# A change to a kernel

A Trainium2 kernel in Tile for eight cores. Each change is traced through the code before it is run; then its result is given, and at the end why.

## The inputs

From the reference program:

~~~python
D_MODEL = 1024
BATCH = 1
SEQ = 128
DEPTH = 2
DEC_BATCH = 1
DEC_SEQ = 256
PAST_LEN = 128
GRID_W = 64
N_MIXERS = 2
N_CONV_LAYERS = (DEPTH + 1) // 2
N_DN_LAYERS = DEPTH // 2
D_FF = 2816
CONV_WIDTH = 31
DN_HEADS = 8
DN_DK = 128
DN_DV = 128
DN_QK = DN_HEADS * DN_DK
DN_VD = DN_HEADS * DN_DV
DN_PROJ = 2 * DN_QK + 2 * DN_VD + 4 * DN_HEADS
DN_SHORT_CONV = 3
DN_CHUNK = 64
N_MOD = 9
DEEPNORM_ALPHA = (2.0 * DEPTH) ** 0.25
DEEPNORM_BETA = (8.0 * DEPTH) ** -0.25
LN_EPS = 1e-5
kernel_name = "hybrid_conv_deltanet_flow_step"
_drawn_inputs = setup_float32
def setup_float32(seed: int = 0) -> dict:
    key = jax.random.key(0)
    ks = jax.random.split(key, 32)
    f32 = jnp.float32
    nrm = lambda i, shape, s: jax.random.normal(ks[i], shape, f32) * s
    d = D_MODEL
    dt = jnp.exp(jax.random.uniform(ks[24], (N_DN_LAYERS, 2, DN_HEADS), f32, np.log(1e-3), np.log(1e-1)))
    return {
        "x_prompt": nrm(0, (BATCH, SEQ, d), 1.0),
        "x_sample": nrm(1, (DEC_BATCH, DEC_SEQ, d), 1.0),
        "state_delta": nrm(2, (DEC_BATCH, N_DN_LAYERS, 2, DN_HEADS, DN_DK, DN_DV), 0.3),
        "c": nrm(3, (DEC_BATCH, d), 1.0),
        "c_ctx": nrm(4, (d,), 1.0),
        "w_mod": nrm(5, (DEPTH, d, N_MOD * d), 0.5 * d ** -0.5),
        "b_mod": nrm(6, (DEPTH, N_MOD * d), 0.02),
        "ln_g": 1.0 + nrm(7, (DEPTH, 3, d), 0.02),
        "ln_b": nrm(8, (DEPTH, 3, d), 0.02),
        "ffn_w_in": nrm(9, (DEPTH, 2, d, 2 * D_FF), d ** -0.5),
        "ffn_w_out": nrm(10, (DEPTH, 2, D_FF, d), DEEPNORM_BETA * D_FF ** -0.5),
        "cv_w1": nrm(11, (N_CONV_LAYERS, d, 2 * d), d ** -0.5),
        "cv_b1": nrm(12, (N_CONV_LAYERS, 2 * d), 0.02),
        "cv_dw": nrm(13, (N_CONV_LAYERS, CONV_WIDTH, d), CONV_WIDTH ** -0.5),
        "cv_dwb": nrm(14, (N_CONV_LAYERS, d), 0.02),
        "cv_ln_g": 1.0 + nrm(15, (N_CONV_LAYERS, d), 0.02),
        "cv_ln_b": nrm(16, (N_CONV_LAYERS, d), 0.02),
        "cv_w2": nrm(17, (N_CONV_LAYERS, d, d), DEEPNORM_BETA * d ** -0.5),
        "cv_b2": nrm(18, (N_CONV_LAYERS, d), 0.02),
        "dn_w_in": nrm(19, (N_DN_LAYERS, d, DN_PROJ), d ** -0.5),
        "dn_conv": nrm(20, (N_DN_LAYERS, DN_SHORT_CONV, 2 * DN_QK + DN_VD), DN_SHORT_CONV ** -0.5),
        "dn_a_log": jnp.log(jax.random.uniform(ks[21], (N_DN_LAYERS, 2, DN_HEADS), f32, 1.0, 16.0)),
        "dn_dt_bias": jnp.log(jnp.expm1(dt)),
        "dn_norm_g": 1.0 + nrm(22, (N_DN_LAYERS, DN_DV), 0.02),
        "dn_w_out": nrm(23, (N_DN_LAYERS, DN_VD, d), DEEPNORM_BETA * DN_VD ** -0.5),
    }
def setup_float32(seed=0):
    import zlib
    import numpy as np
    out = dict(_drawn_inputs(seed))
    spreads = {}
    factors = {'cv_b1': 8.0,
     'cv_dwb': 8.0,
     'cv_ln_g': 31.196,
     'cv_ln_b': 30.938,
     'cv_b2': 8.0,
     'dn_norm_g': 58.929}
    for name, (base, spread) in spreads.items():
        noise = np.random.default_rng([zlib.crc32(name.encode()), seed]).standard_normal(out[name].shape)
        drawn = base * np.exp(spread * noise) if base else spread * noise
        out[name] = __import__('jax').numpy.asarray(drawn.astype(out[name].dtype))
    for name, factor in factors.items():
        out[name] = (out[name] * factor).astype(out[name].dtype)
    return out
def setup_inputs():
    return {k: jnp.asarray(v).astype(jnp.bfloat16) for k, v in setup_float32(0).items()}
~~~

## The kernel

This version passes the check below. Parts that the changes do not touch are left out, as marked.

~~~python
import concourse.bass as bass
import concourse.tile as tile
from concourse import mybir
BF = mybir.dt.bfloat16
F32 = mybir.dt.float32
I32 = mybir.dt.int32
AF = mybir.ActivationFunctionType
ALU = mybir.AluOpType
A8 = ("core_a", "core_b", "hbm")
GROUPS = [list(range(8))]
ALPHA = 4.0 ** 0.25
EPS = 1e-5
KT = [(0, 128), (128, 128), (256, 96)]
def input_shard_spec():
    return {
        "x_prompt": (None, A8, None),
        "state_delta": (None, None, None, A8, None, None),
        "ffn_w_out": (None, None, A8, None),
        "cv_dw": (None, None, A8),
        "cv_dwb": (None, A8),
        "cv_w2": (None, A8, None),
        "dn_w_out": (None, A8, None),
    }
def kernel(tc, ins, outs):
# ... lines 25 to 30 left out
    with es:
        cp = es.enter_context(tc.tile_pool(name="const", bufs=1))
        wp = es.enter_context(tc.tile_pool(name="wts", bufs=1))
        ap = es.enter_context(tc.tile_pool(name="act", bufs=1))
        sp = es.enter_context(tc.tile_pool(name="small", bufs=4))
        wm_es = contextlib.ExitStack()
        wmp = wm_es.enter_context(tc.tile_pool(name="wm", bufs=1))
        ps_ff = es.enter_context(tc.tile_pool(name="psff", bufs=2, space=bass.MemoryType.PSUM))
        ps_wo = es.enter_context(tc.tile_pool(name="pswo", bufs=2, space=bass.MemoryType.PSUM))
        ps_rd = es.enter_context(tc.tile_pool(name="psrd", bufs=2, space=bass.MemoryType.PSUM))
        ps_dn = es.enter_context(tc.tile_pool(name="psdn", bufs=2, space=bass.MemoryType.PSUM))
        V, S, G, T = nc.vector, nc.scalar, nc.gpsimd, nc.tensor
        def tt(out, a, b, op, eng=None):
            return (eng or V).tensor_tensor(out=out, in0=a, in1=b, op=op)
        def mul(out, a, b, eng=None):
            return tt(out, a, b, ALU.mult, eng)
        def add(out, a, b, eng=None):
            return tt(out, a, b, ALU.add, eng)
        def ts(out, a, s1, op0, s2=None, op1=None, eng=None):
            kw = dict(out=out, in0=a, scalar1=s1, scalar2=s2, op0=op0)
            if op1 is not None:
                kw["op1"] = op1
            return (eng or V).tensor_scalar(**kw)
        def stt(out, a, s, b, op0, op1):
            return V.scalar_tensor_tensor(out=out, in0=a, scalar=s, in1=b, op0=op0, op1=op1)
        def rsqrt(v, n, tag):
            y = sp.tile([128, n], F32, name="rs_y" + tag, tag="rs_y" + tag, bufs=2)
            a = sp.tile([128, n], F32, name="rs_a" + tag, tag="rs_a" + tag)
            ts(y[:].bitcast(I32), v.bitcast(I32), -0.5, ALU.mult, 1597463007.0, ALU.add)
            for _ in range(2):
                mul(a[:], y[:], y[:])
                stt(a[:], a[:], -0.5, v, ALU.mult, ALU.mult)
                stt(y[:], a[:], 1.5, y[:], ALU.add, ALU.mult)
            return y
        def rsqrt_act(v, n, tag):
            y = sp.tile([128, n], F32, name="ra" + tag, tag="ra" + tag, bufs=2)
            tc.add_manual_dep(S.activation(y[:], v, AF.Ln).ins, loads[-1], NOSYNC, reason="table set")
            S.activation(y[:], y[:], AF.Exp, scale=-0.5)
            return y
        loads = []
        def load_tables(name):
            i = S.preload_act_table_set(name)
            tc.keep_in_program_order(i)
            loads.append(i.ins.name)
        LNEXP, TANH = "natural_log_exp_and_others", "exp_and_others"
        ln11 = []
        ones_f = cp.tile([128, 128], F32, name="ones_f")
        G.memset(ones_f[:], 1.0)
        idf = cp.tile([128, 128], F32, name="idf")
        G.affine_select(out=idf[:], in_=ones_f[:], pattern=[[-1, 128]], compare_op=ALU.is_equal, fill=0.0,
                        base=0, channel_multiplier=1)
        idb = cp.tile([128, 128], BF, name="idb")
        G.tensor_copy(out=idb[:], in_=idf[:])
        ones_b = cp.tile([128, 128], BF, name="ones_b")
        V.memset(ones_b[:], 1.0)
        r1024 = cp.tile([8, 1], F32, name="r1024")
        V.memset(r1024[:], 1.0 / 1024.0)
        warm = cp.tile([128, 1], F32, name="warm")
        onesd = cp.tile([128, 128], BF, name="onesd")
        V.memset(onesd[:], 1.0 / 1024.0)
        tri = cp.tile([128, 2, 128], F32, name="tri")
        negm = cp.tile([128, 2, 128], F32, name="negm")
        zero_f = cp.tile([128, 128], F32, name="zero_f")
# ... lines 94 to 98 left out
        blk = cp.tile([128, 128], BF, name="blk")
        t8 = cp.tile([128, 8, 16], F32, name="t8")
# ... lines 101 to 104 left out
        n2i = cp.tile([128, 128], BF, name="n2i")
        ts(n2i[:], idf[:], -2.0, ALU.mult)
        nid = cp.tile([128, 128], BF, name="nid")
        tt(nid[:], ones_b[:], idb[:], ALU.subtract)
        qks = cp.tile([128, 4], F32, name="qks")
# ... lines 110 to 112 left out
        def rows_tile(name, parts, eng=None):
            n = sum(p[1] for p in parts)
            rt = cp.tile([n, 128], BF, name=name)
            o = 0
            for src, k in parts:
                (eng or S.dma_start)(out=rt[o:o + k, :], in_=src)
                o += k
            return rt, n
        def rows_T(name, rt, n):
            ps = ps_dn.tile([128, 128], BF, name="psT", tag="dn")
            T.transpose(ps[:, 0:n], rt[:], idb[0:n, 0:n])
            ct = cp.tile([128, n], F32, name=name + "T")
            V.tensor_copy(out=ct[:], in_=ps[:, 0:n])
            return ct
        SYNC = mybir.DependencyInfo(mybir.DependencyClass.Sync, mybir.DependencyReason.DATA)
        NOSYNC = mybir.DependencyInfo(mybir.DependencyClass.NoSync, mybir.DependencyReason.DATA)
        wq = []
        depth = [8]
        def wdma(out, in_):
            i = nc.sync.dma_start(out=out, in_=in_)
            if len(wq) >= depth[0]:
                tc.add_manual_dep(i.ins, wq[-depth[0]].ins.name, SYNC, reason="weight queue depth")
            wq.append(i)
        def kp(ap2):
            return ap2.rearrange("(k p) n -> p k n", p=128)
# ... lines 138 to 141 left out
        xr = cp.tile([48, 1024], BF, name="xr")
        S.dma_start(out=xr[0:16, :], in_=ins["x_prompt"][0])
        S.activation(warm[:], ones_f[:, 0:1], AF.Silu)
        wmA = wmp.tile([128, 8, 256], BF, name="wmA")
# ... lines 146 to 150 left out
        def ln_rows(l):
            return rows_tile("rows_l%d" % l, [
                (ins["b_mod"][l].rearrange("(r p) -> r p", p=128), 72),
                (ins["ln_g"][l].rearrange("s (r p) -> (s r) p", p=128), 24),
                (ins["ln_b"][l].rearrange("s (r p) -> (s r) p", p=128), 24),
            ], wdma)
# ... lines 157 to 159 left out
        def load_ffn_in(l, j):
            w = wp.tile([128, 8, 2, 352], BF, name="wi%d%d" % (l, j), tag="wi", bufs=2)
            v = ins["ffn_w_in"][l, j].rearrange("(k p) (h n) -> k p h n", p=128, h=2)
            for k in range(8):
                wdma(w[:, k], v[k][:, :, ds(pid * 352, 352)])
                if held:
                    o, i = held.pop(0)
                    nc.sync.dma_start(out=o, in_=i)
            return w
        def load_ffn_out(l, j):
            w = wp.tile([128, 3, 1024], BF, name="wo%d%d" % (l, j), tag="wo", bufs=2)
            for k, (o, n) in enumerate(KT):
                wdma(w[0:n, k, :], ins["ffn_w_out"][l, j][o:o + n])
            return w
        w_in, w_out = {}, {}
        w_in[0, 0] = load_ffn_in(0, 0)
        wmB = wmp.tile([128, 8, 384], BF, name="wmB")
# ... lines 177 to 179 left out
        r2 = cp.tile([23, 128], BF, name="rows_2")
# ... lines 181 to 189 left out
        wmD = wmp.tile([128, 8, 512], BF, name="wmD")
# ... lines 191 to 199 left out
        cw1 = wp.tile([128, 8, 2, 128], BF, name="cw1")
# ... lines 201 to 204 left out
        cw2 = wp.tile([128, 1, 1024], BF, name="cw2")
        wdma(cw2[:, 0, :], ins["cv_w2"][0])
        w_in[0, 1] = load_ffn_in(0, 1)
        w_out[0, 1] = load_ffn_out(0, 1)
        lnrows.append(ln_rows(1))
        depth[0] = 2
        wmC = wmp.tile([128, 8, 1152], BF, name="wmC")
# ... lines 212 to 215 left out
        dwi = wp.tile([128, 8, 4, 128], BF, name="dwi")
# ... lines 217 to 220 left out
        selin = wp.tile([128, 36, 8], BF, name="selin")
# ... lines 222 to 224 left out
        s0 = wp.tile([128, 2, 128], BF, name="s0")
        wdma(s0[:], ins["state_delta"][0, 0].rearrange("d h k v -> k (d h) v"))
        dwo = wp.tile([128, 1, 1024], BF, name="dwo")
        wdma(dwo[:, 0, :], ins["dn_w_out"][0])
        w_in[1, 1] = load_ffn_in(1, 1)
        w_out[1, 1] = load_ffn_out(1, 1)
        def allgather(dst, src, stream, pat="R p f -> S p R f"):
            with tc.collective(replica_groups=GROUPS, shared_outs=[dst], sems=1, stream=stream) as cc:
                (r,) = cc.sems
                inc = cc.remote_dma_broadcast_einops(dst, src, remote_sem=r, repeat=pat)
                cc.wait_inc(r, inc, acquire=[dst])
        def alltoall(dst, src, stream):
            with tc.collective(replica_groups=GROUPS, shared_outs=[dst], sems=1, stream=stream) as cc:
                (r,) = cc.sems
                inc = cc.remote_dma_broadcast_einops(dst, src, remote_sem=r, rearrange="R p S f -> S p R f")
                cc.wait_inc(r, inc, acquire=[dst])
        events = {}
        clock = [0.0]
        def signal(name, lat=0.0):
            events[name] = clock[0] + lat
        def drive(procs):
            live = [[ready, prio, k, g, None] for k, (g, ready, prio) in enumerate(procs)]
            while live:
                best = None
                for p in live:
                    if p[4] is not None:
                        if p[4] not in events:
                            continue
                        p[0] = max(p[0], events[p[4]])
                        p[4] = None
                    key = (max(p[0], clock[0]), p[1], p[2])
                    if best is None or key < best[0]:
                        best = (key, p)
                p = best[1]
                start = max(p[0], clock[0])
                clock[0] = start
                try:
                    out = next(p[3])
                except StopIteration:
                    live.remove(p)
                    continue
                if isinstance(out, str):
                    p[4] = out
                    continue
                dur, lat, p[1] = out[:3]
                clock[0] = start + dur
                p[0] = clock[0] + lat
        ET = mybir.EngineType
        es.enter_context(tc.manual_schedule(engines={ET.PE}))
        condT = rows_T("cond", rc, nrc)
        sc = cp.tile([128, 8, 2], BF, name="sc")
        S.activation(sc[:].rearrange("p k c -> p c k"), condT[:].rearrange("p (c k) -> p c k", c=2), AF.Silu)
        M = [cp.tile([128, 72, 2], F32, name="M%d" % l) for l in range(2)]
        lnT = {}
        def mod_mm(mine, cols, blocks):
            n = len(blocks)
            ps = ps_rd.tile([128, 2 * n], F32, name="psm", tag="rd")
            for i, j in enumerate(blocks):
                for k in range(8):
                    T.matmul(ps[:, 2 * i:2 * i + 2], lhsT=cols(j, k), rhs=sc[:, k, :], start=k == 0, stop=k == 7)
            V.tensor_copy(out=mine[:, 2 * blocks[0]:2 * blocks[0] + 2 * n], in_=ps[:])
        def mod_tiles(name, nblk):
            return (cp.tile([128, 2 * nblk], F32, name=name + "_m"), cp.tile([128, 8, 2 * nblk], F32, name=name + "_e"))
        def mod_add(l, lo, nblk, ev):
            bT = lnT[l][:, lo:lo + 8 * nblk]
            tc.keep_in_program_order(
                add(M[l][:, lo:lo + 8 * nblk, :], ev[:].rearrange("p r (j c) -> p (r j) c", c=2),
                    bT.unsqueeze(2).broadcast_to([128, 8 * nblk, 2])))
        def mslot(l, s):
            return M[l][:, 8 * s:8 * s + 8, :]
# ... lines 295 to 297 left out
        psx = ps_dn.tile([128, 8, 48], BF, name="psx", tag="dn")
        for k in range(8):
            T.transpose(psx[:, k, :], xr[:, k * 128:(k + 1) * 128], idb[0:48, 0:48])
        xT = cp.tile([128, 8, 48], F32, name="xT")
# ... lines 302 to 304 left out
        sl1 = cp.tile([128, 8, 2], F32, name="sl1")
        ts(sl1[:], mslot(0, 1), 1.0, ALU.add)
        CH = [1, 2, 0]
        COND = [0, 1, 1]
        def bc(t, j):
            return t[:, :, COND[j]:COND[j] + 1].broadcast_to([128, 8, 16])
        def v3(t):
            return t[:].rearrange("p (k t) -> p k t", k=8)
        xa, hs, hg = {}, {}, {}
        def gather_h(j):
            hg[j] = ap.tile([128, 8, 128], BF, name="hg%d" % j, bufs=2)
            allgather(hg[j][:], hs[j][:], "c%d" % j)
        def hk(j, k):
            return hg[j][:, :, k * 16:(k + 1) * 16]
        for j in CH:
            hs[j] = ap.tile([128, 128], BF, name="hs%d" % j, bufs=2)
            tmp = sp.tile([128, 128], F32, name="h0t", tag="h0t")
# ... lines 322 to 324 left out
        for j in CH:
            xa[j] = ap.tile([128, 128], F32, name="xa%d" % j, bufs=2)
            V.tensor_scalar(out=v3(xa[j]), in0=xT[:, :, 16 * j:16 * j + 16], scalar1=ALPHA, scalar2=None, op0=ALU.mult)
        diag = wp.tile([128, 31, 128], BF, name="diag")
        dwT = rows_T("rows_dw", rdw, nrdw)
        for k in range(31):
            i = ts(diag[:, k, :], idb[:], dwT[:, k:k + 1], ALU.mult)
            tc.add_manual_dep(i.ins, last_h.ins.name, NOSYNC, reason="after the first gathers")
        GA, C = {}, {}
        SQ, EV = {}, []
        R2 = {}
        def gate_const(l, s):
            g = cp.tile([128, 8, 2], F32, name="gate%d%d" % (l, s))
            f = 1.0 if s == 1 else (0.5 if l == 0 else 0.25)
            ts(g[:], mslot(l, 3 * s + 2), f, ALU.mult)
            GA[l, s] = g
        def ln_const(l, s):
# ... lines 342 to 345 left out
            if (l, s) == (1, 2):
                C[l, s] = (None, None, gx, bx)
                return
            nl, ns = (l, s + 1) if s < 2 else (l + 1, 0)
            g1 = cp.tile([128, 8, 2], F32, name="g1_%d%d" % (l, s))
            b1 = cp.tile([128, 8, 2], F32, name="b1_%d%d" % (l, s))
            ga = cp.tile([128, 8, 2], F32, name="ga_%d%d" % (l, s))
            ba = cp.tile([128, 8, 2], F32, name="ba_%d%d" % (l, s))
# ... lines 354 to 360 left out
        P_R = 0.0
        def pf(j):
            return 1.0 + 0.1 * CH.index(j)
        def residual_ln(j, yr, l, s):
            ps = ps_rd.tile([128, 128], F32, name="psrd", tag="rd")
            for r in range(8):
                T.matmul(ps[:], lhsT=idb[:], rhs=yr[:, r, :], start=r == 0, stop=r == 7 and (l, s) != (0, 1))
            if (l, s) == (0, 1):
                T.matmul(ps[:], lhsT=idb[:], rhs=R2["b2x"][:].rearrange("p k t -> p (k t)"), start=False, stop=True)
            r = ap.tile([128, 128], F32, name="r%d" % j)
            mul(v3(r), ps[:].rearrange("p (k t) -> p k t", k=8), bc(GA[l, s], j))
            add(r[:], r[:], xa[j][:])
            rs = ap.tile([128, 2, 128], BF, name="rs%d" % j)
            SQ[j] = S.activation(rs[:, 1, :], r[:], AF.Square)
            V.tensor_copy(out=rs[:, 0, :], in_=r[:])
            if (l, s) == (1, 2) and j == 0:
                keep_warm(7)
            if (l, s) == (1, 1):
                keep_warm(12 if j == 0 else 4, ps_dn, "dn")
            yield 0.5, 1.3, P_R, 0.6
            g1, b1, ga, ba = C[l, s]
            st = ps_rd.tile([128, 2, 16], F32, name="st", tag="rd")
            for k in range(8):
                T.matmul(st[:], lhsT=onesd[:], rhs=rs[:, :, k * 16:(k + 1) * 16], start=k == 0, stop=k == 7)
            if (l, s) == (1, 2) and j != 1:
                keep_warm(16)
            if (l, s) == (1, 1):
                keep_warm(7, ps_dn, "dn")
            m2 = sp.tile([128, 16], F32, name="m2", tag="m2")
            S.activation(m2[:], st[:, 0, :], AF.Square)
            xm = ap.tile([128, 128], F32, name="xm%d" % j)
            tt(v3(xm), v3(r), st[:, 0:1, :].broadcast_to([128, 8, 16]), ALU.subtract)
            v = sp.tile([128, 16], F32, name="var", tag="var")
            tt(v[:], st[:, 1, :], m2[:], ALU.subtract)
            ts(v[:], v[:], 0.0, ALU.max, EPS, ALU.add)
            x1 = ap.tile([128, 128], F32, name="x1%d" % j)
            x2 = ap.tile([128, 128], F32, name="x2%d" % j)
            by_act = (l, s) == (1, 1) or ((l, s) == (1, 2) and j != CH[0])
            y = (rsqrt_act if by_act else rsqrt)(v[:], 16, "l%d" % j)
            mul(v3(x1), v3(xm), bc(ga if g1 is None else g1, j))
            if (l, s) == (1, 1):
                ln11.append(j)
                if len(ln11) == 3:
                    load_tables(TANH)
            yb = y[:].unsqueeze(1).broadcast_to([128, 8, 16])
            mul(v3(x1), v3(x1), yb)
            if g1 is None:
                xo = ap.tile([128, 128], BF, name="xo%d" % j)
                add(v3(xo), v3(x1), bc(ba, j))
                hs[j] = xo
                yield 0.4, 3.4, P_R, 1.9
                return
            hs[j] = ap.tile([128, 128], BF, name="hs%d" % j, bufs=2)
            add(v3(hs[j]), v3(x1), bc(b1, j))
            yield 0.4, 2.8, P_R
            gather_h(j)
            mul(v3(x2), v3(xm), bc(ga, j), eng=G)
            mul(v3(x2), v3(x2), yb, eng=G)
            xa[j] = ap.tile([128, 128], F32, name="xa%d" % j, bufs=2)
            add(v3(xa[j]), v3(x2), bc(ba, j), eng=G)
            yield 0.0, 2.0, pf(j)
        def out_half(yp, parts, q):
            po = ps_wo.tile([128, 4, 128], F32, name="pswo", tag="wo")
            for b in range(4):
                blk = 4 * q + b
                for m, (w, a) in enumerate(parts):
                    T.matmul(po[:, b, :], lhsT=w[:, blk * 128:(blk + 1) * 128], rhs=a,
                             start=m == 0, stop=m == len(parts) - 1)
            dst = yp[:, :, 4 * q:4 * q + 4, :].rearrange("p s b t -> p b s t")
            src = po[:].rearrange("p b (s t) -> p b s t", s=8)
            EV.append(S.activation(dst, src, AF.Copy))
        YR = {}
        glu_mul = []
        def out_proj(j, parts):
            yp = ap.tile([128, 8, 8, 16], BF, name="yp%d" % j)
            d = 4 * len(parts) * 0.062
            out_half(yp, parts, 0)
            yield d, 0.0, P_R + 0.1
            out_half(yp, parts, 1)
            yr = ap.tile([128, 8, 128], BF, name="yr%d" % j)
            alltoall(yr[:], yp[:].rearrange("p s b t -> p s (b t)"), "c%d" % j)
            YR[j] = yr
            yield d, 2.8, P_R
        def ffn(j, l, jj):
            wi, wo = w_in[l, jj], w_out[l, jj]
            act = ap.tile([128, 3, 128], BF, name="act%d" % j)
            if (l, jj) == (0, 0) and j == CH[0]:
                acc = {}
                for m in range(3):
                    for h in range(2):
                        pool, tag = ((ps_ff, "ff"), (ps_wo, "wo"), (ps_dn, "dn"))[m]
                        acc[m, h] = pool.tile([128, 128], F32, name="psf%d%d" % (m, h), tag=tag)
                for k in range(8):
                    for m, (o, n) in enumerate(KT):
                        for h in range(2):
                            T.matmul(acc[m, h][0:n, :], lhsT=wi[:, k, h, o:o + n], rhs=hk(j, k), start=k == 0, stop=k == 7)
                for m, (o, n) in enumerate(KT):
                    sg = sp.tile([128, 128], F32, name="sg", tag="sg")
                    S.activation(sg[0:n, :], acc[m, 1][0:n, :], AF.Silu)
                    mul(act[0:n, m, :], acc[m, 0][0:n, :], sg[0:n, :])
                yield 4.5, 1.2, pf(j)
            for m, (o, n) in enumerate(KT if not ((l, jj) == (0, 0) and j == CH[0]) else []):
                ps = ps_ff.tile([128, 2, 128], F32, name="psff", tag="ff")
# ... lines 464 to 466 left out
                sg = sp.tile([128, 128], F32, name="sg", tag="sg")
                if l == 0:
                    S.activation(sg[0:n, :], ps[0:n, 1, :], AF.Silu)
                else:
                    S.activation(sg[0:n, :], ps[0:n, 1, :], AF.Tanh, scale=0.5)
                    if jj == 1 and j == CH[2] and m == 2:
                        load_tables(LNEXP)
                    i = stt(sg[0:n, :], sg[0:n, :], 1.0, ps[0:n, 1, :], ALU.add, ALU.mult)
                    tc.add_manual_dep(i.ins, glu_mul[-1].ins.name, NOSYNC, reason="frees its bank first")
                glu_mul.append(mul(act[0:n, m, :], ps[0:n, 0, :], sg[0:n, :]))
                yield 1.1, 0.9 if m == 2 else 0.0, pf(j), 0.2 if l == 0 else 0.45
            yield from out_proj(j, [(wo[0:n, m, :], act[0:n, m, :]) for m, (o, n) in enumerate(KT)])
        cdiag = wp.tile([128, 9, 128], BF, name="cdiag")
        msk = cp.tile([128, 2, 8], F32, name="msk")
# ... lines 481 to 483 left out
        mh = cp.tile([128, 2], F32, name="mh")
        V.tensor_copy(out=mh[:].unsqueeze(2), in_=msk[:, :, ds(pidv, 1)])
        pad_p = cp.tile([128, 158], BF, name="pad_p")
        pad_h = cp.tile([128, 4, 94], BF, name="pad_h")
        pad_v = cp.tile([128, 10, 64], BF, name="pad_v")
        for t in (pad_p, pad_h, pad_v):
            V.memset(t[:], 0.0)
        def keep_warm(n, pool=None, tag="rd"):
            ps = (pool or ps_rd).tile([128, 128], F32, name="pswarm", tag=tag)
            for _ in range(n):
                T.matmul(ps[:], lhsT=idb[:], rhs=idb[:], start=True, stop=True)
        def conv_in(j):
            ps = ps_ff.tile([128, 2, 128], F32, name="psff", tag="ff")
# ... lines 497 to 499 left out
            sg = sp.tile([128, 128], F32, name="sg", tag="sg")
# ... lines 501 to 505 left out
            else:
                a = sp.tile([128, 128], BF, name="aglu", tag="aglu")
# ... lines 508 to 511 left out
        CS = {}
        def conv_taps(js, srcs):
            for j, src in zip(js, srcs):
                y = ap.tile([128, 128], F32, name="cy%d" % j)
                ys = ap.tile([128, 2, 128], BF, name="cys%d" % j)
                S.activation(ys[:, 1, :], src, AF.Square, bias=R2["dwb"])
                ts(ys[:, 0, :], src, R2["dwb"], ALU.add)
                CS[j] = (y, ys)
            for j, src in zip(js, srcs):
                S.activation(CS[j][0][:], src, AF.Identity, bias=R2["dwb"])
        def conv_stats(j):
            y, ys = CS[j]
            pq = ps_rd.tile([1, 256], F32, name="pq", tag="rd")
            T.matmul(pq[:], lhsT=ones_b[:, 0:1], rhs=ys[:].rearrange("p a t -> p (a t)"), start=True, stop=True)
            q1 = ap.tile([1, 256], F32, name="cq%d" % j)
            V.tensor_copy(out=q1[:], in_=pq[:])
            q8 = ap.tile([8, 256], F32, name="cq8%d" % j)
            allgather(q8[:], q1[:], "c%d" % j, "R p f -> S (R p) f")
            CS[j] = (y, q8)
        def conv_tail(j):
            y, q8 = CS[j]
            pc = ps_rd.tile([128, 2], F32, name="pcs", tag="rd")
            for i in range(2):
                T.matmul(pc[:, i:i + 1], lhsT=q8[:, 128 * i:128 * i + 128], rhs=r1024[:, 0:1], start=True, stop=True)
            m = sp.tile([128, 2], F32, name="cm", tag="cm")
            V.tensor_copy(out=m[:], in_=pc[:])
            v = sp.tile([128, 1], F32, name="cvar", tag="cvar")
            mul(v[:], m[:, 0:1], m[:, 0:1])
            tt(v[:], m[:, 1:2], v[:], ALU.subtract)
            ts(v[:], v[:], 0.0, ALU.max, EPS, ALU.add)
            rs = rsqrt(v[:], 1, "c")
            nm = sp.tile([128, 1], F32, name="cnm", tag="cnm")
            mul(nm[:], m[:, 0:1], rs[:])
            yield 0.1, 3.0, P_R, 1.0
            pb = ps_rd.tile([128, 2, 128], F32, name="pcb", tag="rd")
            T.matmul(pb[:, 0, :], lhsT=rs[:].broadcast_to([128, 128]), rhs=idf[:], start=True, stop=True)
            T.matmul(pb[:, 1, :], lhsT=nm[:].broadcast_to([128, 128]), rhs=idf[:], start=True, stop=True)
            t = sp.tile([128, 128], F32, name="h0t", tag="h0t")
            mul(t[:], y[:], pb[:, 0, :])
            tt(t[:], t[:], pb[:, 1, :], ALU.subtract)
            a = ap.tile([128, 128], BF, name="ca%d" % j)
            S.activation(a[:], t[:], AF.Silu, bias=R2["cb"], scale=R2["cg"])
            yield 0.4, 1.4, P_R, 0.4
            yield from out_proj(j, [(cw2[:, 0, :], a[:])])
        def conv(j):
# ... lines 557 to 559 left out
            if j == 0:
                yield 1.0, 1.2, pf(j)
                psc = ps_dn.tile([128, 128], F32, name="psc", tag="dn")
                for k in range(31):
                    T.matmul(psc[:], lhsT=diag[:, k, :], rhs=pad_p[:, k:k + 128], start=k == 0, stop=k == 30)
                    if k % 8 == 7:
                        yield 0.6, 0.0, P_R + 0.2
                conv_taps([0], [psc[:]])
                yield 0.5, 0.8, P_R
            elif j == 1:
                signal("cin", 2.0)
                yield 1.0, 0.0, P_R
                yield "taps"
            else:
                yield "cin"
                yield 1.0, 1.4, pf(j)
                psc = ps_dn.tile([128, 256], F32, name="psc2", tag="dn")
                keep_warm(10)
                taps = [(diag[:, k, :], pad_h[:, :, k:k + 64]) for k in range(31)]
                taps += [(diag[:, 12 + i, :], pad_v[:, i:i + 4, :]) for i in range(7)]
                for i, (w, x) in enumerate(taps):
                    T.matmul(psc[:], lhsT=w, rhs=x, start=i == 0, stop=i == 37)
                    if i % 8 == 7:
                        yield 1.1, 0.0, P_R + 0.1
                conv_taps([1, 2], [psc[:, 0:128], psc[:, 128:256]])
                signal("taps", 2.0)
                yield 0.8, 1.3, P_R + 0.1
            conv_stats(j)
            yield 0.2, 2.6, P_R
            yield from conv_tail(j)
        D = {}
        def dn_setup():
            dp = es.enter_context(tc.tile_pool(name="dnp", bufs=1, reuse_waits="tile"))
            D["p"] = dp
            sel = dp.tile([128, 36], BF, name="sel")
            tc.keep_in_program_order(V.tensor_copy(out=sel[:].unsqueeze(2), in_=selin[:, :, ds(pidv, 1)]))
            D["sel"] = sel
            nega = dp.tile([128, 2], F32, name="nega")
            S.activation(nega[:], sel[:, 32:34], AF.Exp)
            ts(nega[:], nega[:], -1.0, ALU.mult)
            dtb = dp.tile([128, 2], F32, name="dtb")
            V.tensor_copy(out=dtb[:], in_=sel[:, 34:36])
            D["nega"], D["dtb"] = nega, dtb
            D["qkvp"] = [dp.tile([128, 3, 130], BF, name="qkvp0"), dp.tile([128, 3, 258], BF, name="qkvp1")]
            for t in D["qkvp"]:
                V.memset(t[:], 0.0)
            D["zs"] = [dp.tile([128, 128], BF, name="zs0"), dp.tile([128, 256], BF, name="zs1")]
            D["la"] = dp.tile([128, 3, 2], F32, name="la")
            D["y"] = dp.tile([128, 3, 2], F32, name="ygate")
            D["beta"] = dp.tile([128, 3, 2], F32, name="beta")
            hng = dp.tile([128, 1], F32, name="hng")
# ... lines 611 to 614 left out
        def dn_proj(j):
# ... lines 616 to 618 left out
            pgt = ps_rd.tile([4, 128], F32, name="psgt", tag="rd")
            for k in range(8):
                T.matmul(pgt[:], lhsT=D["sel"][:, 4 * k:4 * k + 4], rhs=hk(j, k), start=k == 0, stop=k == 7)
            gt = dp.tile([4, 128], F32, name="gt%d" % j)
            V.tensor_copy(out=gt[:], in_=pgt[:])
            qkvp = D["qkvp"][st]
            def part(q):
                ps = ps_ff.tile([128, 128], F32, name="psp%d" % q, tag="ff")
                for k in range(8):
                    T.matmul(ps[:], lhsT=dwi[:, k, q, :], rhs=hk(j, k), start=k == 0, stop=k == 7)
                if q < 3:
                    S.activation(qkvp[:, q, 1 + 128 * c:129 + 128 * c], ps[:], AF.Copy)
                return ps
# ... lines 632 to 637 left out
            pg = ps_rd.tile([128, 4], F32, name="psg", tag="rd")
# ... lines 639 to 646 left out
            zt = sp.tile([128, 128], F32, name="zt", tag="sg")
# ... lines 648 to 650 left out
        OG, FIN = {}, {}
        def dn_stream(st, chunks):
# ... lines 653 to 655 left out
            L = 128 * nC
# ... lines 657 to 664 left out
            m = sp.tile(gs, F32, name="mgate", tag="mgate")
            ab = sp.tile(gs, F32, name="abgate", tag="abgate")
            tg = sp.tile(gs, F32, name="tgate", tag="tgate")
            w = sp.tile(gs, F32, name="wgate", tag="wgate")
            e = sp.tile(gs, F32, name="egate", tag="egate")
# ... lines 670 to 679 left out
            psqk = ps_ff.tile([128, 2, L], F32, name="psqk", tag="ff")
# ... lines 681 to 683 left out
            psv = ps_wo.tile([128, L], F32, name="psv", tag="wo")
            for k in range(3):
                T.matmul(psv[:], lhsT=cdiag[:, 6 + k, :], rhs=qkvp[:, 2, k:k + L], start=k == 0, stop=k == 2)
            qk = dp.tile([128, 2, L], F32, name="qk" + n)
            S.activation(qk[:], psqk[:], AF.Tanh, scale=0.5)
            stt(qk[:], qk[:], 1.0, psqk[:], ALU.add, ALU.mult)
            sq = dp.tile([128, 2, L], BF, name="sq" + n)
            S.activation(sq[:], qk[:], AF.Square)
            vt = dp.tile([128, L], F32, name="vt" + n)
            vT = dp.tile([128, L], BF, name="vT" + n)
# ... lines 694 to 698 left out
            pss = ps_rd.tile([128, 2 * nC], F32, name="pss", tag="rd")
# ... lines 700 to 703 left out
            ss = sp.tile([128, 2 * nC], F32, name="ss", tag="ss")
# ... lines 705 to 708 left out
            E = dp.tile([128, 2, 2, 128], F32, name="E" + n, tag="E", bufs=1)
            Ei = dp.tile([128, nC, 2, 128], BF, name="Ei" + n)
            Es = dp.tile([128, nC, 2, 128], BF, name="Es" + n)
            egB = dp.tile([128, nC, 2, 128], BF, name="egB" + n)
            cols = dp.tile([128, nC, 6], F32, name="cols" + n)
            for ci, j in enumerate(chunks):
                pg = ps_dn.tile([128, 2, 130], F32, name="pgB", tag="dn")
# ... lines 716 to 728 left out
            ecol = dp.tile([128, nC, 6], F32, name="ecol" + n)
            S.activation(ecol[:], cols[:], AF.Exp)
            neg = dp.tile([128, nC, 2], F32, name="neg" + n)
            ts(neg[:], ecol[:, :, 0:2], -1.0, ALU.mult)
            yield 0.6 * nC, (1.0 if nC == 1 else 0.2), pr, 0.9 * nC
            qkn = dp.tile([128, 2, L], BF, name="qkn" + n)
            ktok = dp.tile([128, nC, 128], BF, name="ktok" + n)
            vtok = dp.tile([128, nC, 128], BF, name="vtok" + n)
            psb = ps_ff.tile([128, 2, L], F32, name="psb", tag="ff")
# ... lines 738 to 743 left out
            PT = dp.tile([128, nC, 2, 128], BF, name="PT" + n)
            X = dp.tile([128, nC, 2, 128], BF, name="X" + n)
            qg = dp.tile([128, nC, 2, 128], BF, name="qg" + n)
            kd = dp.tile([128, nC, 2, 128], BF, name="kd" + n)
            pks = []
            for ci, j in enumerate(chunks):
                kT = qkn[:, 1, 128 * ci:128 * ci + 128]
                pk = ps_ff.tile([128, 2, 128], F32, name="pk", tag="ff")
# ... lines 752 to 755 left out
            def bcP(t):
                return t[:].unsqueeze(1).broadcast_to([128, nP, 128])
            Xf = X[:].rearrange("p c d f -> p (c d) f")
            XD = dp.tile([128, nP, 128], BF, name="XD" + n)
            Vv = dp.tile([128, nP, 128], BF, name="V0" + n)
# ... lines 761 to 764 left out
            pst = ps_dn.tile([128, nC, 2, 128], BF, name="pst", tag="dn")
# ... lines 766 to 773 left out
            pt = ps_dn.tile([128, nP, 128], BF, name="ptA", tag="dn")
            for p in range(nP):
                T.transpose(pt[:, p, :], XD[:, p, :], idb[:])
            ADT = dp.tile([128, nP, 128], BF, name="ADT" + n)
            add(ADT[:], pt[:], bcP(idb))
            A = dp.tile([128, nP, 128], BF, name="A" + n)
            add(A[:], Xf, bcP(idb), eng=G)
            yield 0.062 * nP, 0.5 * X1, pr
            VT = None
            U = dp.tile([128, nC, 2, 128], BF, name="U" + n)
# ... lines 784 to 787 left out
            for it in range(6):
                if st == 1:
                    keep_warm(3)
                pa = ps_dn.tile([128, nP, 128], F32, name="pa", tag="dn")
# ... lines 792 to 797 left out
                IE = dp.tile([128, nP, 128], BF, name="IE" + n, bufs=2)
# ... lines 799 to 811 left out
                pb = ps_ff.tile([128, nP, 128], F32, name="pb", tag="ff")
# ... lines 813 to 815 left out
                if 2 <= it < 5:
                    pc = ps_wo.tile([128, nP, 128], F32, name="pc", tag="wo")
                    for p in range(nP):
                        T.matmul(pc[:, p, :], lhsT=Vv[:, p, :], rhs=IE[:, p, :], start=True, stop=True)
                    VT = dp.tile([128, nP, 128], BF, name="VT" + n, bufs=2)
                    ts(VT[:], pc[:], -1.0, ALU.mult)
                    pd *= 2
                Vv = dp.tile([128, nP, 128], BF, name="Vn" + n, bufs=2)
# ... lines 824 to 828 left out
                if st == 1 and it == 2:
                    for d in range(2):
                        ci = 0 if d == 0 else nC - 1
                        p1 = ps_rd.tile([128, 128], F32, name="p1", tag="rd")
                        T.matmul(p1[:], lhsT=qkn[:, 1, 128 * ci:128 * ci + 128], rhs=St[d, 0], start=True, stop=True)
                        rr[d] = dp.tile([128, 128], BF, name="r%d%s" % (d, n), bufs=2)
                        stt(rr[d][:], p1[:], neg[:, ci, d:d + 1], vtok[:, ci, :], ALU.mult, ALU.add)
                yield pd, 0.9, pr, 0.3 * nC
            fin = dp.tile([128, 2, 128], BF, name="fin" + n)
            for step in range(nC):
                cis = [step, nC - 1 - step]
                if st == 1 and step > 0:
                    for d in range(2):
                        ci = cis[d]
                        p1 = ps_rd.tile([128, 128], F32, name="p1", tag="rd")
                        T.matmul(p1[:], lhsT=qkn[:, 1, 128 * ci:128 * ci + 128], rhs=St[d, step], start=True, stop=True)
                        rr[d] = dp.tile([128, 128], BF, name="r%d%s" % (d, n), bufs=2)
                        stt(rr[d][:], p1[:], neg[:, ci, d:d + 1], vtok[:, ci, :], ALU.mult, ALU.add)
                    yield 0.12, 0.7, pr
                for d in range(2):
                    ci = cis[d]
                    p2 = ps_dn.tile([128, 128], F32, name="p2", tag="dn")
# ... lines 851 to 857 left out
                if st == 1 and step + 1 < nC:
                    for d in range(2):
                        ci = cis[d]
                        p3 = ps_dn.tile([128, 128], F32, name="p3", tag="dn")
                        T.matmul(p3[:], lhsT=kd[:, ci, d, :], rhs=U[:, ci, d, :], start=True, stop=True)
                        sn = dp.tile([128, 128], BF, name="sn%d" % d)
# ... lines 864 to 866 left out
            po = (ps_wo if st == 1 else ps_rd).tile([128, nC, 128], F32, name="po", tag="wo" if st == 1 else "rd")
# ... lines 868 to 877 left out
            osq = dp.tile([128, nC, 128], BF, name="osq" + n)
            so = sp.tile([128, nC], F32, name="so", tag="so")
            for ci in range(nC):
                S.activation(osq[:, ci, :], po[:, ci, :], AF.Square, accum_out=so[:, ci:ci + 1])
            ts(so[:], so[:], 1.0 / 128.0, ALU.mult, EPS, ALU.add)
            on = rsqrt_act(so[:], nC, "o%d" % st)
            otok = dp.tile([128, nC, 128], BF, name="otok" + n)
            for ci in range(nC):
                if ci == 0:
                    S.activation(otok[:, ci, :], po[:, ci, :], AF.Copy, scale=on[:, ci:ci + 1])
                else:
                    ts(otok[:, ci, :], po[:, ci, :], on[:, ci:ci + 1], ALU.mult)
            if st == 0:
                for d in range(2):
                    p3 = ps_dn.tile([128, 128], F32, name="p3", tag="dn")
# ... lines 893 to 896 left out
            pot = ps_dn.tile([128, nC, 128], BF, name="pot", tag="dn")
            for ci in range(nC):
                T.transpose(pot[:, ci, :], otok[:, ci, :], idb[:])
            og = dp.tile([128, nC, 128], BF, name="og" + n)
            stt(og[:].rearrange("p c f -> p (c f)"), pot[:].rearrange("p c f -> p (c f)"), D["hng"][:], D["zs"][st][:],
                ALU.mult, ALU.mult)
            for ci, j in enumerate(chunks):
                OG[j] = og[:, ci, :]
            if st == 1:
                signal("og", 1.2)
            yield 0.12 * nC, 0.8, pr
        def modulation():
            mBm, mBe = mod_tiles("mB", 3)
            mod_mm(mBm, lambda j, k: wmB[:, k, j * 128:(j + 1) * 128], [0, 1, 2])
            allgather(mBe[:], mBm[:], "m")
            yield 0.7, 2.6, 0.0
            mod_add(0, 16, 3, mBe)
            gate_const(0, 0)
            ln_const(0, 0)
            signal("c00", 1.0)
            yield 0.0, 6.0, 0.0
            mDm, mDe = mod_tiles("mD", 4)
            mod_mm(mDm, lambda j, k: wmD[:, k, j * 128:(j + 1) * 128], [0, 1, 2, 3])
            allgather(mDe[:], mDm[:], "m")
            r2T = rows_T("rows_2", r2, nr2)
            R2.update(cg=r2T[:, 0:1], cb=r2T[:, 1:2], b2=r2T[:, 2:10], b1=r2T[:, 10:12], dwb=r2T[:, 12:13],
                      ng=r2T[:, 13:14], dn=r2T[:, 14:23])
            hb = cp.tile([128, 1], F32, name="hb")
            ts(hb[:], r2T[:, 11:12], 0.5, ALU.mult)
            R2["hb"] = hb
            b2x = cp.tile([128, 8, 16], BF, name="b2x")
            V.tensor_copy(out=b2x[:], in_=R2["b2"].unsqueeze(2).broadcast_to([128, 8, 16]))
            R2["b2x"] = b2x
            yield 0.9, 2.6, 0.0
            mod_add(0, 40, 4, mDe)
            gate_const(0, 1)
            gate_const(0, 2)
            ln_const(0, 1)
            signal("c01")
            yield 0.0, 22.0, 3.0
            mCm, mCe = mod_tiles("mC", 9)
            lnT[1] = rows_T("rows_l1", *lnrows[1])
            for h in range(3):
                mod_mm(mCm, lambda j, k: wmC[:, k, j * 128:(j + 1) * 128], [3 * h, 3 * h + 1, 3 * h + 2])
                yield 0.9, 0.5, 3.0
            allgather(mCe[:], mCm[:], "m")
            yield 0.0, 3.0, 0.0
            mod_add(1, 0, 9, mCe)
            for s in range(3):
                gate_const(1, s)
            ln_const(0, 2)
            signal("c02")
            yield 0.0, 8.0, 0.0
            ln_const(1, 0)
            yield 0.0, 8.0, 0.0
            ln_const(1, 1)
            yield 0.0, 8.0, 0.0
            ln_const(1, 2)
            signal("c12")
            yield 0.0, 0.0, 9.0
        def state_out():
            yield "state"
            fin = FIN[0]
            fing = D["p"].tile([128, 8, 256], BF, name="fing")
            allgather(fing[:], fin[:].rearrange("p d v -> p (d v)"), "m")
            for d in range(2):
                nc.sync.dma_start(out=outs[2][0, 0].rearrange("d h k v -> k h d v")[:, :, d, :],
                                  in_=fing[:, :, 128 * d:128 * d + 128])
            yield 0.0, 0.0, 9.0
        def chain(j):
            yield from ffn(j, 0, 0)
            yield "c00"
            yield from residual_ln(j, YR[j], 0, 0)
            yield "c01"
            yield from conv(j)
            yield from residual_ln(j, YR[j], 0, 1)
            yield from ffn(j, 0, 1)
            yield "c02"
            yield from residual_ln(j, YR[j], 0, 2)
            yield from ffn(j, 1, 0)
            if j == CH[0]:
                yield "c12"
                wm_es.close()
                dn_setup()
                signal("dn")
            yield "dn"
            yield from residual_ln(j, YR[j], 1, 0)
            yield from dn_proj(j)
            if j == 0:
                yield "snewt"
                yield from dn_stream(0, [0])
                signal("state", 8.0)
            elif j == 1:
                yield "og"
            else:
                yield "pa"
                yield from dn_stream(1, [1, 2])
            yield from out_proj(j, [(dwo[:, 0, :], OG[j])])
            yield from residual_ln(j, YR[j], 1, 1)
            yield from ffn(j, 1, 1)
            yield from residual_ln(j, YR[j], 1, 2)
            xs = ap.tile([16, 1024], BF, name="xs%d" % j)
            for h in range(2):
                pt = ps_dn.tile([16, 512], BF, name="pf%d" % h, tag="dn")
                for k in range(4):
                    T.transpose(pt[:, k * 128:(k + 1) * 128], hs[j][:, (4 * h + k) * 16:(4 * h + k + 1) * 16], idb[:])
                if h == 0:
                    S.activation(xs[:, 0:512], pt[:], AF.Copy)
                else:
                    V.tensor_copy(out=xs[:, 512:1024], in_=pt[:])
            xg = ap.tile([128, 1024], BF, name="xg%d" % j)
            allgather(xg[:], xs[:], "c%d" % j, "R p f -> S (R p) f")
            dst = outs[0][0] if j == 0 else outs[1][0][128 * (j - 1):128 * j]
            nc.sync.dma_start(out=dst, in_=xg[:])
            yield 0.6, 0.0, 9.0
        drive([(chain(1), 2.2, pf(1)), (chain(2), 2.9, pf(2)), (chain(0), 3.6, pf(0)), (modulation(), 7.0, 0.0),
               (state_out(), 0.0, 9.0)])
        for i in EV[-2:]:
            tc.add_manual_dep(SQ[2].ins, i.ins.name, NOSYNC, reason="ready first")
~~~

## The check

Each version is built for the chip and then run in the instruction-level simulator with its race detector on. The run must end, and the outputs must be finite and agree with the reference within bounds. A version can fail by a data race, a semaphore race, a deadlock, NaN or inf, wrong values, a read of memory that it has not written, or a refusal by the build. The simulator fills memory that was never written with NaN and refuses most reads of bytes that still belong to an earlier tile. Tile gives a tile its slot at its first write; tiles of one tag take their slots in the order in which the code first writes them, while other ready work may be reordered; a deadlock over slots is found when the kernel is built. The race detector takes semaphore waits and drains, with what follows from them, as order. Queue order serves between TensorE's matmuls and transposes, except in the row-tile case below; on another engine it does not order a compute instruction's write after an earlier compute instruction's read, whatever the distance. It also counts as data races, when nothing orders them, two engines on one PSUM bank and 32-partition quadrant, reads included; two matmuls from different row tiles of one tiling mode into one bank and quadrant; and two Pool instructions in which different Q7 cores both read or both write the same 16 partitions, the cores being counted from each operand's start partition. A wait on an engine's compute instruction covers its earlier compute instructions. Most reads of SBUF or PSUM bytes last written under another tensor's name are refused, padding included.

## Change 1, to the kernel above

~~~diff
--- before.py
+++ after.py
@@ -419,24 +419,31 @@
             xa[j] = ap.tile([128, 128], F32, name="xa%d" % j, bufs=2)
             add(v3(xa[j]), v3(x2), bc(ba, j), eng=G)
             yield 0.0, 2.0, pf(j)
-        def out_half(yp, parts, q):
-            po = ps_wo.tile([128, 4, 128], F32, name="pswo", tag="wo")
-            for b in range(4):
-                blk = 4 * q + b
-                for m, (w, a) in enumerate(parts):
-                    T.matmul(po[:, b, :], lhsT=w[:, blk * 128:(blk + 1) * 128], rhs=a,
-                             start=m == 0, stop=m == len(parts) - 1)
+        def out_mm(po, parts, q, ms):
+            for m in ms:
+                w, a = parts[m]
+                for b in range(4):
+                    blk = 4 * q + b
+                    T.matmul(po[:, b, :], lhsT=w[:, blk * 128:(blk + 1) * 128], rhs=a, start=m == 0, stop=m == len(parts) - 1)
+        def out_evict(po, yp, q):
             dst = yp[:, :, 4 * q:4 * q + 4, :].rearrange("p s b t -> p b s t")
-            src = po[:].rearrange("p b (s t) -> p b s t", s=8)
-            EV.append(S.activation(dst, src, AF.Copy))
+            EV.append(S.activation(dst, po[:].rearrange("p b (s t) -> p b s t", s=8), AF.Copy))
         YR = {}
         glu_mul = []
         def out_proj(j, parts):
             yp = ap.tile([128, 8, 8, 16], BF, name="yp%d" % j)
-            d = 4 * len(parts) * 0.062
-            out_half(yp, parts, 0)
-            yield d, 0.0, P_R + 0.1
-            out_half(yp, parts, 1)
+            M_ = len(parts)
+            po = [ps_wo.tile([128, 4, 128], F32, name="pswo", tag="wo") for q in range(2)]
+            if M_ > 1:
+                for q in range(2):
+                    out_mm(po[q], parts, q, range(M_ - 1))
+                yield 8 * (M_ - 1) * 0.062, 0.0, P_R + 0.1
+            for q in range(2):
+                out_mm(po[q], parts, q, [M_ - 1])
+                out_evict(po[q], yp, q)
+                if q == 0:
+                    yield 0.25, 0.0, P_R + 0.1
+            d = 0.25
             yr = ap.tile([128, 8, 128], BF, name="yr%d" % j)
             alltoall(yr[:], yp[:].rearrange("p s b t -> p s (b t)"), "c%d" % j)
             YR[j] = yr
@@ -474,7 +481,7 @@
                     i = stt(sg[0:n, :], sg[0:n, :], 1.0, ps[0:n, 1, :], ALU.add, ALU.mult)
                     tc.add_manual_dep(i.ins, glu_mul[-1].ins.name, NOSYNC, reason="frees its bank first")
                 glu_mul.append(mul(act[0:n, m, :], ps[0:n, 0, :], sg[0:n, :]))
-                yield 1.1, 0.9 if m == 2 else 0.0, pf(j), 0.2 if l == 0 else 0.45
+                yield 1.1, 0.0, pf(j)
             yield from out_proj(j, [(wo[0:n, m, :], act[0:n, m, :]) for m, (o, n) in enumerate(KT)])
         cdiag = wp.tile([128, 9, 128], BF, name="cdiag")
         msk = cp.tile([128, 2, 8], F32, name="msk")
~~~

### Trace

**Step 1. The diff, hunk by hunk.**
- Hunk 1a: `out_half` becomes `out_mm` and `out_evict`. The loop nest changes from b outside, m inside to m outside, b inside. It touches `po` (tag "wo", pool `ps_wo`, 2 bufs) and `yp`.
- Hunk 1b: `out_proj` makes both `po` tiles up front. With more than one part it issues parts 0..M_-2 for both halves, yields, then issues the last part and the eviction of each half.
- Hunk 2: the `ffn` yield after each m becomes `yield 1.1, 0.0, pf(j)`. It drops a latency and a fourth field and touches no buffer.

**Step 2. Shapes and legality.** `po` is [128, 4, 128] F32, so 4 x 128 x 4 = 2048 bytes per partition, exactly one PSUM bank. Block b occupies columns 128b..128b+127. Each matmul writes 128 columns, and `w[:, blk * 128:(blk + 1) * 128]` is 128 columns of bf16, as before. `KT` gives parts of 128, 128 and 96 rows, with weight and activation cut to the same n. `blk = 4 * q + b` runs 0..3 and 4..7, so the 1024 columns are covered once. The operands are legal, since TensorE writes PSUM and ScalarE reads it.

**Step 3. Does holding both "wo" slots over a yield deadlock?** For an FFN, M_ = 3, and the first piece opens po[0] and po[1], both slots of `ps_wo`. TensorE is under `manual_schedule`. If another chain issued a "wo" write during that yield, its matmul would wait for a slot whose eviction needs a later TensorE instruction. The yield is `8 * (M_ - 1) * 0.062, 0.0, P_R + 0.1`, that is 0.992, latency 0, priority 0.1. `drive` picks the smallest (max(ready, clock), priority, index), so only a process at priority below 0.1, or tied with it, can come between.

Another FFN enters its `out_proj` at `pf(j)`, at least 1.0, and cannot. `residual_ln` and `modulation` steps at 0.0 use "rd" and "dn" in the printed lines. The conv output projection can enter at `P_R` after `yield 0.4, 1.4, P_R, 0.4`.

**Step 4. The conv case by the clock.** Chain 1's first FFN piece runs 2.2 to 6.7 and its `out_proj` about 8.5 to 10.0. Chain 2's runs from about 12.2 and chain 0's from about 19.3, all before any conv tail, since `c01` is signalled near 21.9. Chains 1 and 2 meet at "taps" near 34.3. Their conv projections fall near 42.0 and 42.6, and chain 0's near 47.6. Chain 1 then needs `residual_ln` and its gather (ready near 52.4) and three FFN steps before its next three-part `out_proj`. No conv projection falls inside a three-part one.

**Step 5. The delta-net users of "wo".** `psv`, `pc` and, for st == 1, `po` also take "wo"; the priority `pr` is on a left-out line. `dn_stream(1, ...)` follows chain 2's `residual_ln(1, 0)` and `dn_proj`, whose yields add up to several microseconds beyond `ffn(1, 0)`. Chain 0 trails by only a few. On the other side, `load_tables(TANH)` fires at the third (1,1) norm, a placing that suits the (1,1) FFNs coming after all three norms and so after the streams. These lines suggest no overlap, though `dn_proj` is partly left out, so this is not a full proof. One-part projections (M_ = 1) write and evict each half within one step, so they hold nothing open.

**Step 6. Accumulation bits in `out_mm`, M_ = 3, q = 0.** The call is `out_mm(po[q], parts, q, range(M_ - 1))`, so m = 0 then m = 1, with `start=m == 0`. The Trainium skill's PSUM page states that a matmul with `first_mm` clears the written bits, not the data, over the whole 2 KiB bank on the quadrants written. A matmul without it adds where the bit is set and overwrites where the bit is clear. All outputs span 128 partitions, so all four quadrants are involved every time.

- m = 0, b = 0, start: clears the bank, writes columns 0..127, bits set on 0..127.
- m = 0, b = 1, start: clears the bank again, block 0 included; only columns 128..255 have bits.
- m = 0, b = 2, start: only columns 256..383 have bits.
- m = 0, b = 3, start: only columns 384..511 have bits.
- m = 1, b = 0, no start: bit clear, so the m = 0 product is overwritten; the bit becomes set.
- m = 1, b = 1 and b = 2: overwritten likewise.
- m = 1, b = 3: bit set, so it adds correctly.
- After the yield, m = 2, b = 0..3: all bits set, all add.

Blocks 0, 1 and 2 therefore end as part 1 plus part 2, and block 3 as the full sum. q = 1 goes the same way in its own bank. Does any line restore part 0? `out_evict` copies `po` straight to `yp`, and nothing adds it again.

The earlier nest ran m inside b, so each block's group finished before the next start cleared the bank, and finished data survives because only bits are cleared. The new nest keeps four groups open in one bank.

**Step 7. The early FFN piece, which also interleaves groups.** In `ffn(0, 0)` for CH[0], `acc[m, h]` are six separate PSUM tiles, two in each of three pools, each padded to its own bank. A start there does not clear another group's bits, so it is clean. `mod_mm` keeps k inside i, so its groups close in turn. The fault is confined to `out_mm`.

**Step 8. One-part calls.** For conv and delta-net, M_ = 1 gives `out_mm(..., [0])` with start and stop both true on every block. Each block overwrites, and cleared bits do no harm. Those projections stay right.

**Step 9. Size of the error.** Each FFN on each core loses its first 128 of 352 hidden rows for six of eight output blocks. `alltoall` followed by the sum over r in `residual_ln` carries that loss from all eight cores, so about 36 percent of the hidden terms are missing from 768 of 1024 channels. This happens in all four FFNs. Values stay finite because every column was written by a matmul.

**Step 10. Races and unwritten reads.** ScalarE reads `po` after the last matmul on it, an order Tile tracks by tile access; `po[1]` is in another bank while `po[0]` is evicted. Every column is written under `po`'s name before the read. The new yields alter emission order only.

**Step 11. Weighing.** The bit clearing is certain on every schedule and, by the PSUM page, raises no error on the chip. A slot deadlock at build would come earlier, but steps 3 to 5 find no intruder in the printed order, with some doubt left for the unseen delta-net priority. The forecast is a run that ends with finite outputs far from the reference.

Verdict before the run: it gives wrong values (chance of passing: 3 in 100).

### Result

The version deadlocked.

~~~text
concourse.bass_interp.DeadlockException: Deadlock detected!
Core 0, ins I-3944, InstActivation from kernel.py::374 deadlocked waiting for instruction I-4030, InstActivation from kernel.py::430 to start in instruction I-3944
Core 0, ins I-3944, InstActivation from kernel.py::374 deadlocked waiting for instruction I-4035, InstActivation from kernel.py::430 to start in instruction I-3944
Core 0, ins I-3985, InstMatmult from kernel.py::384 deadlocked waiting for instruction I-3944, InstActivation from kernel.py::374 to complete in instruction I-3985
Core 0, ins I-3986, InstMatmult from kernel.py::384 deadlocked waiting for instruction I-3944, InstActivation from kernel.py::374 to complete in instruction I-3986
Core 0, ins I-3986, InstMatmult from kernel.py::384 deadlocked waiting for instruction I-3985, InstMatmult from kernel.py::384 to start in instruction I-3986
Core 0, ins I-3987, InstMatmult from kernel.py::384 deadlocked waiting for instruction I-3986, InstMatmult from kernel.py::384 to start in instruction I-3987
Core 0, ins I-3989, InstMatmult from kernel.py::384 deadlocked waiting for instruction I-394
~~~

## Trying a fix

I-3944, line 374's Square for `SQ[2]`, must start after I-4030 and I-4035, line 430's evictions, under the closing `EV[-2:]` dependency. The statistics matmuls from I-3985, line 384, wait for I-3944. They precede the last projection's last-part matmuls in TensorE's fixed order, which feed those evictions: a cycle. The message is cut inside I-3989's line. Hunk 2 dropped the 0.9 latency and `out_proj` gained yields; `drive` then chose another order, likely with chain 0's projection late. A repair that keeps this dependency can place the statistics after every eviction: 36, two for each of 18 projections. A wait there keeps the "ready first" dependency and the change's schedule elsewhere. Step 6's separate slip remains: here let only `b == 0` start a bank.

~~~diff
--- before.py
+++ after.py
@@ -379,4 +379,6 @@
                 keep_warm(12 if j == 0 else 4, ps_dn, "dn")
             yield 0.5, 1.3, P_R, 0.6
+            if (l, s) == (1, 2) and j == 2:
+                yield "ev36"
             g1, b1, ga, ba = C[l, s]
             st = ps_rd.tile([128, 2, 16], F32, name="st", tag="rd")
@@ -425,5 +427,6 @@
                 for b in range(4):
                     blk = 4 * q + b
-                    T.matmul(po[:, b, :], lhsT=w[:, blk * 128:(blk + 1) * 128], rhs=a, start=m == 0, stop=m == len(parts) - 1)
+                    T.matmul(po[:, b, :], lhsT=w[:, blk * 128:(blk + 1) * 128], rhs=a,
+                             start=m == 0 and b == 0, stop=m == len(parts) - 1)
         def out_evict(po, yp, q):
             dst = yp[:, :, 4 * q:4 * q + 4, :].rearrange("p s b t -> p b s t")
@@ -445,4 +448,5 @@
                     yield 0.25, 0.0, P_R + 0.1
             d = 0.25
+            signal("ev%d" % len(EV))
             yr = ap.tile([128, 8, 128], BF, name="yr%d" % j)
             alltoall(yr[:], yp[:].rearrange("p s b t -> p s (b t)"), "c%d" % j)
~~~

The last `out_proj` signals at 36 evictions, so chain 2's statistics follow both dependency targets in TensorE's order and the cycle opens. Each bank is cleared once; blocks 1 to 3 then find clear bits, overwrite at m = 0 and add afterwards. A count too high would leave `drive` without a ready process, but three chains times six projections times two gives 36. The unseen part is how Tile and the simulator treat groups opened without a start; the written-bit rule supports them. Chance of passing: 82 in 100.

The patched version stopped with an error in the simulator.

~~~text
concourse.bass_interp.WorkerFailure: Worker process crashed during simulation: 1 (exit code 1), 2 (exit code 1), 3 (exit code 1), 4 (exit code 1), 5 (exit code 1), 6 (exit code 1), 7 (exit code 1), 8 (exit code 1)
Worker 1 raised RuntimeError: I-569: start=False matmul into pswo_550 outside an open accumulation group in that PSUM bank (none started, already stopped, or the data belongs to another group): missing start=True?
(The other workers' errors are in this exception's `raised`, and on stderr.)
~~~

### A second try, on top of the first

The run stopped at I-569, before it reached the ordering cycle, so the "ev36" wait is untested; the first try's accumulation patch fell short. It relied on blocks 1 to 3 overwriting where bits are clear. The message refuses a `start=False` matmul into `pswo_550` outside an open group. Block 0's stop at m = 2 would likely close the bank before blocks 1 to 3 finish. Restoring four starts brings back the loss of step 6. A repair needs one group over all 512 columns: a zero matmul opens it, every partial product adds, and only block 3's last part stops it. One-part projections can use closed groups per block as before.

~~~diff
--- before.py
+++ after.py
@@ -422,5 +422,10 @@
             add(v3(xa[j]), v3(x2), bc(ba, j), eng=G)
             yield 0.0, 2.0, pf(j)
+        zero_b = cp.tile([128, 128], BF, name="zero_b")
+        V.memset(zero_b[:], 0.0)
         def out_mm(po, parts, q, ms):
+            one = len(parts) == 1
+            if not one and ms[0] == 0:
+                T.matmul(po[:], lhsT=idb[:], rhs=zero_b[:].unsqueeze(1).broadcast_to([128, 4, 128]), start=True, stop=False)
             for m in ms:
                 w, a = parts[m]
@@ -428,5 +433,5 @@
                     blk = 4 * q + b
                     T.matmul(po[:, b, :], lhsT=w[:, blk * 128:(blk + 1) * 128], rhs=a,
-                             start=m == 0 and b == 0, stop=m == len(parts) - 1)
+                             start=one, stop=one or (m == len(parts) - 1 and b == 3))
         def out_evict(po, yp, q):
             dst = yp[:, :, 4 * q:4 * q + 4, :].rearrange("p s b t -> p b s t")
~~~

The opening matmul covers the whole bank, sets every written bit and stores zero, so all twelve block matmuls add inside one group, which closes before the eviction. The two halves lie in separate banks. `zero_b` costs 256 bytes per partition. The remaining risks are the broadcast moving operand and the "ev36" order, which no run has yet reached; the count of 36 does not change. Chance of passing: 80 in 100.

The patched version passed the check.

The run confirms order and groups together, on no chip; neither last-try hunk was tested alone. "before it reached the ordering cycle", "untested" and "which no run has yet reached" are false: the cycle stops the build, and the first patched version got past it with the "ev36" wait. "needs one group over all 512 columns" overstates: by the written-bit rule clear bits make blocks 1 to 3 overwrite, so the first try's sums were already right and the zero matmul is extra work. The second try only meets the simulator's demand for an open group, and its message does not tell which of the three listed cases I-569 met. Naming chain 0 was a guess. The wait removes the cycle: it gives up running chain 2's final statistics before the last projection's last-part matmuls, an order that the kept edge rules out.

## Why change 1 failed

The deciding rule is the code's: a hand-made edge must not contradict the TensorE order that `manual_schedule(engines={ET.PE})` takes from `drive`. The tail picks its targets by list position, so nothing ties them to matmuls before `st`. In the kernel before the change, the old yields placed the evictions so that the edge closed no cycle.

For the bank, the rule is step 6's, with one group kept open until its last matmul; the b-outer nest used to close each block's group.

On a chip. The build stops while the instructions are being ordered, so no program exists and nothing reaches a chip.

The trace in hindsight. Step 10 went wrong: "The new yields alter emission order only." Emission order is the TensorE order under `manual_schedule`, and the printed tail `EV[-2:]` with `SQ[2].ins` depends on it. Step 1 did not list `EV.append` in `out_evict` as feeding that tail, and no step visited it. Steps 3 to 5 sought a deadlock over "wo" slots only. Asking which evictions are last in `EV`, and whether their matmuls precede chain 2's last `st`, would have exposed the dependence before the run.

Step 11 therefore ranked wrongly: a cycle in the order comes before any value.

Steps 6 and 9 describe a real second fault, which no run showed as wrong values. The patched version lacks it: in a three-part projection only the zero matmul starts the bank, and every block product adds to it.

To carry over. When a change alters yields or splits work under a manual TensorE order, look up every hand-made dependency, above all one chosen by list position, such as `EV[-2:]`, and check that the matmuls feeding the instruction waited for still come before the matmuls that need the waiting instruction.
